# Tree-masked attention kernel: packed key tiles, mask codes via matmul, hand-ordered engine programs and staged V re-layout

A Trainium2 kernel in Tile, reviewed for correctness before it was run.

## The reference

~~~python
import numpy as np
def setup_inputs():
    batch, heads, seq, dim = 8, 12, 512, 64
    depth = int(np.log2(seq))
    return {
        "Q": np.random.randn(batch, heads, seq, dim).astype(np.float32),
        "K": np.random.randn(batch, heads, seq, dim).astype(np.float32),
        "V": np.random.randn(batch, heads, seq, dim).astype(np.float32),
    }
def reference(Q: np.ndarray, K: np.ndarray, V: np.ndarray) -> np.ndarray:
    batch, heads, seq, dim = Q.shape
    scale = 1.0 / np.sqrt(dim)
    mask = np.zeros((seq, seq))
    for i in range(seq):
        mask[i, i] = 1
        parent = i
        while parent > 0:
            parent = (parent - 1) // 2
            mask[i, parent] = 1
    scores = np.einsum('bhqd,bhkd->bhqk', Q, K) * scale
    scores = scores + (1 - mask) * (-1e9)
    weights = np.exp(scores - np.max(scores, axis=-1, keepdims=True))
    weights = weights / (np.sum(weights, axis=-1, keepdims=True) + 1e-10)
    return np.einsum('bhqk,bhkd->bhqd', weights, V).astype(np.float32)
import numpy as _np_drawn
_drawn = setup_inputs
def setup_inputs():
    _np_drawn.random.seed(105976188)
    return _drawn()
~~~

## The kernel

A first version; none has passed the check yet.

The kernel computes softmax attention in which each of 512 heap nodes attends only to itself and its ancestors. Keys are permuted by the PE transpose into one tile of the top 128 nodes plus four tiles that pair each leaf slot with its possible level-7 parents. The mask enters as a small matmul of path codes accumulated under the scores. Head pairs are software-pipelined in a fixed order, with V rows copied ahead of use into two rotating `vts` layouts and loads, copies and stores issued from hand-written per-step programs.

~~~python
from contextlib import ExitStack
import numpy as np
import ml_dtypes
import concourse.bass as bass
import concourse.tile as tile
from concourse import bass_utils, mybir
from concourse._compat import with_exitstack
CODE = 2048.0
CODE_ROWS = 40
NOUT = 22
BEHIND = 48
UNITS = (
    ("A", 0), ("B", 0), ("L", 3), ("L", 1), ("A", 3), ("B", 3),
    ("T", 0), ("T", 3), ("T", 2), ("T", 1),
    ("A", 2), ("B", 2), ("L", 0), ("L", 2), ("A", 1), ("B", 1),
)
ROWS = {"T": 0, "L": 32, "A": 64, "B": 96}
TOP = 6
TILE2 = (0, 12, 10, 2)
SELF = (2, 3, 2, 3)
ORDER = (2, 0, 3, 1)
PLACE = (1, 3, 0, 2)
def _psum_unit(u):
    return 9 * (u % 2) + u // 2
def _slot_layout(t):
    found = sorted((_psum_unit(u), ROWS[kind]) for u, (kind, s) in enumerate(UNITS) if s == t)
    return [r for _, r in found], [u for u, _ in found]
def _nodes(u0):
    return np.concatenate(
        [4 * (ROWS[kind] + np.arange(32)) + t for kind, t in UNITS[u0:u0 + 4]]
    )
def _path(n):
    return [1.0 if c == "1" else -1.0 for c in bin(n + 1)[3:]]
def _mask_codes():
    k1 = np.zeros((64, 128), np.float32)
    q1 = np.zeros((64, 4, 128), np.float32)
    k2 = np.zeros((64, 128), np.float32)
    q2 = np.zeros((64, 4, 128), np.float32)
    def key(codes, row, bits, col, node):
        path = _path(node)
        assert len(path) <= bits
        codes[row:row + len(path), col] = np.array(path) * CODE
        codes[row + bits, col] = -len(path) * CODE
    def query(codes, row, bits, col, node):
        path = _path(node)[:bits]
        codes[(slice(row, row + len(path)),) + col] = path
        codes[(row + bits,) + col] = 1.0
    for c, node in enumerate(_nodes(TOP)):
        key(k1, 0, 7, c, node)
    for t in range(4):
        for c, node in enumerate(_nodes(TILE2[t])):
            key(k2, 10 * t, 9, c, node)
        for p in range(128):
            node = 4 * p + t
            query(q1, 0, 7, (PLACE[t], p), node)
            if p >= 32:
                query(q2, 10 * (SELF[t] if p < 64 else t), 9, (PLACE[t], p), node)
    return np.concatenate([k1, q1.reshape(64, -1), k2, q2.reshape(64, -1)], axis=1)
def _permutations():
    eye = np.eye(128, dtype=np.float32)
    out = [eye[:, r:r + 32] for r in (0, 64, 32, 96)]
    for t in range(4):
        out += [eye[:, r:r + 32] for r in _slot_layout(t)[0]]
    return np.concatenate(out, axis=1)
@with_exitstack
def kernel_body(
    ctx: ExitStack,
    tc: tile.TileContext,
    Q: bass.AP,
    K: bass.AP,
    V: bass.AP,
    out: bass.AP,
):
    nc = tc.nc
    B, H, S, D = Q.shape
    P = nc.NUM_PARTITIONS
    assert S == 512 and D == 64 and P == 128 and (B * H) % 4 == 0
    scale = float(1.0 / np.sqrt(D))
    NH = B * H
    NQ = NH // 4
    NP = 2 * NQ
    KB, VB = 8, 16
    assert NH % VB == 0
    fp32 = mybir.dt.float32
    bf16 = mybir.dt.bfloat16
    AF = mybir.ActivationFunctionType
    ALU = mybir.AluOpType
    Qr = Q.rearrange("b h (p t) d -> p (b h) (t d)", t=4)
    Kr = K.rearrange("b h (p t) d -> p (b h) (t d)", t=4)
    Vr = V.rearrange("b h (p t) d -> p (b h) (t d)", t=4)
    Or = out.rearrange("b h (p t) d -> p (b h) (t d)", t=4)
    perm_dram = nc.inline_tensor(_permutations().astype(ml_dtypes.bfloat16), name="tree_perms")
    code_dram = nc.inline_tensor(
        _mask_codes()[0:CODE_ROWS].astype(ml_dtypes.bfloat16), name="tree_codes"
    )
    ctx.enter_context(tc.manual_schedule())
    consts = ctx.enter_context(tc.tile_pool(name="consts", bufs=1))
    loads = ctx.enter_context(tc.tile_pool(name="loads", bufs=4))
    vloads = ctx.enter_context(tc.tile_pool(name="vloads", bufs=3))
    work = ctx.enter_context(tc.tile_pool(name="work", bufs=4))
    etpool = ctx.enter_context(tc.tile_pool(name="etpool", bufs=3))
    small = ctx.enter_context(tc.tile_pool(name="small", bufs=4))
    opool = ctx.enter_context(tc.tile_pool(name="opool", bufs=NOUT))
    psS = ctx.enter_context(tc.tile_pool(name="psS", bufs=1, space=bass.MemoryType.PSUM))
    psT = ctx.enter_context(tc.tile_pool(name="psT", bufs=1, space=bass.MemoryType.PSUM))
    psO = ctx.enter_context(tc.tile_pool(name="psO", bufs=1, space=bass.MemoryType.PSUM))
    ptile = consts.tile([P, 640], bf16)
    codes = consts.tile([P, 1280], bf16)
    first = {}
    for name, src in (("K", Kr), ("Q", Qr)):
        first[name] = consts.tile([P, 2, 4, D], fp32, name=f"first{name}")
    def first_load(eng, name, src):
        eng.dma_start(
            out=first[name][:, :, :, :].rearrange("p h t d -> p h (t d)"), in_=src[:, 0:2, :]
        )
    first_load(nc.sync, "K", Kr)
    nc.scalar.dma_start(out=ptile[:, :], in_=perm_dram.ap())
    first_load(nc.scalar, "Q", Qr)
    nc.sync.dma_start(out=codes[0:CODE_ROWS, :], in_=code_dram.ap())
    nc.sync.dma_start(out=codes[64:64 + CODE_ROWS, :], in_=code_dram.ap())
    qperm = ptile[:, 0:128]
    perms = [ptile[:, 128 + 128 * t:256 + 128 * t] for t in range(4)]
    k1code = codes[:, 0:128]
    q1code = codes[:, 128:640]
    k2code = codes[:, 640:768]
    q2code = codes[:, 768:1280]
    warm = small.tile([P, 1], fp32, name="warm")
    nc.vector.memset(warm[:, :], 0.0)
    nc.scalar.activation(out=warm[:, :], in_=warm[:, :], func=AF.Exp, scale=scale)
    NV = 2
    NE = 3
    vts, e2s = [], []
    for n in range(NE):
        e2_n = consts.tile([P, 2, 4, 128], bf16, name=f"e2_{n}")
        nc.vector.memset(e2_n[:, :, :, 0:32], 0.0)
        e2s.append(e2_n)
    for n in range(NV):
        vt_n = consts.tile([P, VB, 5, D + 2], bf16, name=f"vt{n}")
        nc.vector.memset(vt_n[:, :, :, D:D + 1], 1.0)
        vts.append(vt_n)
    qsts, ksts, vsts = {}, {}, {}
    qTs, kTs, kqps, obs, ets, ofs = {}, {}, {}, {}, {}, {}
    def load(kept, pool, name, size, src, h0, n):
        b = h0 // size
        if b not in kept:
            kept[b] = pool.tile([P, size, 4, D], bf16, name=name)
        nc.gpsimd.dma_start(
            out=kept[b][:, h0 % size:h0 % size + n, :, :].rearrange("p h t d -> p h (t d)"),
            in_=src[:, h0:h0 + n, :],
        )
    def load_qk(h0, n):
        load(ksts, loads, "kst", KB, Kr, h0, n)
        load(qsts, loads, "qst", KB, Qr, h0, n)
    def load_v(h0, n):
        load(vsts, vloads, "vst", VB, Vr, h0, n)
    def spread_top(o, h0=0, h1=VB):
        for j in range(4):
            nc.gpsimd.tensor_copy(
                out=vts[o % NV][32 * j:32 * j + 32, h0:h1, 0, 0:D],
                in_=vsts[o][0:32, h0:h1, UNITS[TOP + j][1], :],
            )
    def spread_leaves(o, r, h0, h1):
        p = 64 if r else 0
        nc.vector.tensor_copy(
            out=vts[o % NV][p:p + 64, h0:h1, 1 + r:4 + r:2, 0:D],
            in_=vsts[o][64:128, h0:h1, r:3 + r:2, :],
        )
    def spread_l7(o, quad, h0, h1):
        first, slot, step = ((2, 0, 3), (2, 2, -1), (1, 3, -3), (1, 1, 1))[quad]
        src = vsts[o][32:64, h0:h1, slot, :]
        src = bass.AP(
            src.tensor, src.offset, [list(src.ap[0]), list(src.ap[1]), [step * D, 2], [1, D]]
        )
        nc.vector.tensor_copy(
            out=vts[o % NV][32 * quad:32 * quad + 32, h0:h1, first:first + 3:2, 0:D], in_=src
        )
    def transpose_one(dst, i, a, t, units, st, perm):
        step = units[1] - units[0]
        if units[2] - units[1] == step:
            dst = dst[64 * a:64 * a + 64, units[0]:units[3] + 1:step, :]
        else:
            gap = units[2] - units[0]
            dst = dst[64 * a:64 * a + 64, units[0]:units[0] + 2 * gap, :].rearrange(
                "p (x y) c -> p x y c", x=2
            )[:, :, 0:2, :]
        nc.tensor.transpose(
            out=dst, in_=st[2 * i // KB][:, 2 * i % KB + a, t, :], identity=perm
        )
    def transpose(i):
        kqp = psT.tile([P, 2, 32, 32], bf16, name="kqp")
        kqps[i] = kqp
        for t in range(4):
            for a in range(2):
                transpose_one(kqp[:, 0, :, :], i, a, t, _slot_layout(t)[1], ksts, perms[t])
        for x, t in enumerate(ORDER):
            for a in range(2):
                transpose_one(
                    kqp[:, 1, :, :], i, a, t, [2 * x, 2 * x + 1, 2 * x + 9, 2 * x + 10],
                    qsts, qperm,
                )
    def evac(i):
        kq = work.tile([P, 2, 16, 32], bf16, name="kq")
        kTs[i] = kq[:, 0, :, :]
        qTs[i] = kq[:, 1, :, :].rearrange("p (t u) c -> p t (u c)", t=4)
        src = kqps[i][:, :, 0:18, :]
        src = bass.AP(
            src.tensor, src.offset,
            [list(src.ap[0]), [1024, 2], [32, 8], [9 * 32, 2], [1, 32]],
        )
        nc.vector.tensor_copy(
            out=kq[:, :, :, :].rearrange("p k (x y) c -> p k x y c", y=2), in_=src
        )
    def keys(i, a, u):
        return kTs[i][64 * a:64 * a + 64, u:u + 4, :].rearrange("p u c -> p (u c)")
    def scores1(i):
        sp = psS.tile([P, 2, 512], fp32, name="s1")
        for a in range(2):
            nc.tensor.matmul(
                out=sp[:, a, :], lhsT=k1code[64 * a:64 * a + CODE_ROWS, :],
                rhs=q1code[64 * a:64 * a + CODE_ROWS, :], start=True, stop=False,
            )
        for a in range(2):
            nc.tensor.matmul(
                out=sp[:, a, :], lhsT=keys(i, a, TOP),
                rhs=qTs[i][64 * a:64 * a + 64, :, :].rearrange("p t c -> p (t c)"),
                start=False, stop=True,
            )
        et = etpool.tile([P, 2, 4, 128], bf16, name="e1")
        nc.scalar.activation(
            out=et[:, :, :, :].rearrange("p a t c -> p (a t c)"),
            in_=sp[:, :, :].rearrange("p a c -> p (a c)"),
            func=AF.Exp, scale=scale,
        )
        ets[i] = et
    def scores2(i):
        sp = psS.tile([P, 2, 4, 128], fp32, name="s2")
        flat = sp[:, :, :, :].rearrange("p a t c -> p a (t c)")
        for a in range(2):
            nc.tensor.matmul(
                out=flat[:, a, 32:512], lhsT=k2code[64 * a:64 * a + CODE_ROWS, :],
                rhs=q2code[64 * a:64 * a + CODE_ROWS, 32:512], start=True, stop=False,
            )
        for t, lo, hi in ((2, 32, 192), (0, 192, 256), (3, 288, 448), (1, 448, 512)):
            for a in range(2):
                nc.tensor.matmul(
                    out=flat[:, a, lo:hi], lhsT=keys(i, a, TILE2[t]),
                    rhs=qTs[i][64 * a:64 * a + 64, :, :].rearrange("p t c -> p (t c)")[:, lo:hi],
                    start=False, stop=t == 1,
                )
        nc.scalar.activation(
            out=e2s[i % NE][:, :, :, 32:128].rearrange("p a t c -> p (a t) c"),
            in_=sp[:, :, :, 32:128].rearrange("p a t c -> p (a t) c"),
            func=AF.Exp, scale=scale,
        )
    def values(i):
        obs[i] = ob = psO.tile([P, 2, 512], fp32, name="ob")
        e1, e2, vt = ets[i], e2s[i % NE], vts[(2 * i // VB) % NV]
        def product(e, a, t, tile_v, lo=0, hi=128, **flags):
            nc.tensor.matmul(
                out=ob[lo:hi, a, 65 * t:65 * t + 65],
                lhsT=e[:, a, PLACE[t], lo:hi],
                rhs=vt[:, 2 * i % VB + a, tile_v, 0:D + 1],
                **flags,
            )
        for a in range(2):
            for t in range(4):
                product(e1, a, t, 0, start=t == 0, stop=False)
            for t in (2, 3):
                product(e2, a, t, 1 + t, start=False, stop=False)
        for a in range(2):
            for t in (0, 1):
                product(e2, a, t, 1 + SELF[t], 0, 64, start=False, stop=t == 1)
                product(e2, a, t, 1 + t, 64, 128, start=False, stop=t == 1)
    def norm(i):
        q, r = divmod(i, 2)
        if r == 0:
            ofs[q] = opool.tile([P, 4, 4, D], fp32, name="of")
        o4 = obs[i][:, :, 0:260].rearrange("p a (t c) -> p a t c", c=D + 1)
        rec = small.tile([P, 2, 4, 1], fp32, name="rec")
        nc.vector.reciprocal(out=rec[:, :, :, :], in_=o4[:, :, :, D:D + 1])
        nc.vector.tensor_tensor(
            out=ofs[q][:, 2 * r:2 * r + 2, :, :],
            in0=o4[:, :, :, 0:D],
            in1=rec[:, :, :, :].to_broadcast([P, 2, 4, D]),
            op=ALU.mult,
        )
    def store(eng, q, h0=0, n=4):
        eng.dma_start(
            out=Or[:, 4 * q + h0:4 * q + h0 + n, :],
            in_=ofs[q][:, h0:h0 + n, :, :].rearrange("p h t d -> p h (t d)"),
        )
    def pool_program():
        ops = [(load_qk, 2, 2), (load_v, 0, 4), (load_qk, 4, 4), (load_v, 4, 4)]
        ops += [(load_qk, 8, 4), (spread_top, 0, 0, 4), (load_v, 8, 8), (load_qk, 12, 4)]
        ops += [(spread_top, 0, 4, 8), (load_v, 16, 8), (load_qk, 16, 8), (spread_top, 0, 8, 16)]
        ops += [(load_v, 24, 8), (load_qk, 24, 8), (spread_top, 1, 0, 8)]
        ops += [(load_v, 32, 8), (load_v, 40, 8), (spread_top, 1, 8, 16), (load_qk, 32, 8)]
        stored = 0
        for h in range(40, NH, KB):
            ops.append((load_qk, h, KB))
            if h % VB == KB:
                if h + KB + VB <= NH:
                    ops += [(load_v, h + KB, KB), (load_v, h + VB, KB)]
                ops.append((spread_top, h // VB))
            while 4 * stored + 4 + BEHIND <= h + KB:
                ops.append((store, nc.gpsimd, stored))
                stored += 1
        ops += [(store, nc.gpsimd, q) for q in range(stored, NQ - 1)]
        return ops
    def ready(op, i):
        f, args = op[0], op[1:]
        if f is load_qk:
            return 2 * (i + 3) >= args[0] + args[1] - 4 * KB
        if f is load_v:
            return 2 * i >= args[0] + args[1] - 3 * VB
        if f is spread_top:
            return 2 * i >= VB * (args[0] + 1 - NV)
        return 2 * i >= 4 * (args[1] + 1)
    def spread_vector(i):
        todo = []
        if i == 0:
            todo = [(0, k, 0, 4) for k in range(6)]
        elif i == 1:
            todo = [(0, k, 4, 8) for k in range(6)]
        elif i in (2, 3):
            todo = [(0, k, 8, 16) for k in range(3 * i - 6, 3 * i - 3)]
        elif i < 12:
            todo = [(1, k, 8 * (i // 8), 8 * (i // 8) + 8) for k in ((0,), (1, 2), (3,), (4, 5))[i % 4]]
        else:
            o, k = divmod(i + 6, 8)
            if 2 <= o < NH // VB and k < 6:
                todo = [(o, k, 0, VB)]
        for o, part, h0, h1 in todo:
            if part < 4:
                spread_l7(o, part, h0, h1)
            else:
                spread_leaves(o, part - 4, h0, h1)
    program = pool_program()
    def pool(i):
        while program and ready(program[0], i):
            op = program.pop(0)
            op[0](*op[1:])
    idle = consts.tile([P, 512], bf16)
    nc.vector.memset(idle[:, :], 0.0)
    spin = psS.tile([P, 2, 512], fp32, name="s1")
    for _ in range(7):
        nc.tensor.matmul(
            out=spin[:, 0, :], lhsT=idle[:, 0:128], rhs=idle[:, :], start=True, stop=True
        )
    for kept, name, src in ((ksts, "kst", "K"), (qsts, "qst", "Q")):
        kept[0] = loads.tile([P, KB, 4, D], bf16, name=name)
        nc.vector.tensor_copy(out=kept[0][:, 0:2, :, :], in_=first[src][:, :, :, :])
    pool(-1)
    transpose(0)
    evac(0)
    for i in range(NP + 1):
        if i < NP:
            scores1(i)
            scores2(i)
        if i >= 1:
            values(i - 1)
            norm(i - 1)
        for n in ([i + 1] if i < 2 else [3, 4] if i == 2 else [i + 2]):
            if n < NP:
                transpose(n)
                evac(n)
        spread_vector(i)
        pool(i)
        if i == NP - 1:
            store(nc.sync, NQ - 1, 0, 2)
    assert not program
    store(nc.sync, NQ - 1, 2, 1)
    store(nc.scalar, NQ - 1, 3, 1)
_INS = ['Q', 'K', 'V']
_OUTS = [((8, 12, 512, 64), 'float32')]
def kernel(**inputs):
    import numpy as _np
    import concourse.bacc as _bacc
    import concourse.tile as _tile
    from concourse import mybir as _mybir
    from concourse.bass_utils import run_bass_kernel_spmd as _run
    nc = _bacc.Bacc("TRN2", target_bir_lowering=False, num_devices=1)
    arrays, args = {}, []
    for name in _INS:
        a = _np.ascontiguousarray(inputs[name])
        if a.dtype.kind in "iu":
            a = a.astype(_np.int64)
        arrays[f"in_{name}_dram"] = a
        args.append(nc.dram_tensor(f"in_{name}_dram", a.shape, _mybir.dt.from_np(a.dtype), kind="ExternalInput").ap())
    for i, (shape, dtype) in enumerate(_OUTS):
        dt = _mybir.dt.from_np(_np.dtype(dtype))
        args.append(nc.dram_tensor(f"out_{i}_dram", shape, dt, kind="ExternalOutput").ap())
    with _tile.TileContext(nc) as tc:
        kernel_body(tc, *args)
    r = _run(nc, [arrays], core_ids=[0])
    got = tuple(r.results[0][f"out_{i}_dram"] for i in range(len(_OUTS)))
    return got[0]
~~~

## The check

The check is the build for the chip, then a run in the instruction-level simulator with its race detector on. The run must end, and the outputs must be finite and agree with the reference within bounds. The ways it can end:

A. it passes
B. a data race: two accesses to the same memory (SBUF, PSUM or DRAM) that nothing orders, a PSUM bank conflict among them
C. a semaphore race: a wait that different increments can meet, or an increment or clear that is not ordered with a wait and can change what the wait sees
D. deadlock or hang: instructions wait on each other for ever, whether the build finds the cycle, the simulator stops, or the run times out
E. NaN or inf turns up in an output or on the way
F. wrong values: finite, but they differ from the reference by more than the check allows
G. a read of memory that was never written or still holds another tile's data, or an access out of bounds
H. the build refuses the kernel: no space, an operand or instruction that the hardware rules do not allow, or a check of the builder such as low-precision accumulation
I. the chip stops the program with an error

## The review, before the run

**Mask and layout.** A key whose path is a prefix of the query's scores exactly 0. Any other key gets at most -2048, which is -256 after scale, so its exp is 0. Multiples of 2048 up to 9·2048 are exact in bf16. `TILE2` and `SELF` put every self and parent in the tile used: slots 0 and 3 need L1/L3, slots 1 and 2 need L0/L2. Nodes 127, 255 and 511 also work.

**Transposes and evacuation.** Slot positions are {0,3,6,9}, {7,10,13,16}, {4,5,14,15} and {1,2,11,12}. The evacuation AP reads 0..7 and 9..16, all written. All runs are 32 bf16 wide and aligned.

**PSUM.** `s1`, `s2`, `kqp` and `ob` take two banks each, eight in total. In `values`, only `start=t == 0` clears a bank. Later slots find clear bits and overwrite, then accumulate, matching the zero-region rule on the Trainium skill's "PSUM — Partial Sum Buffer" page. In `scores2` the code matmul writes columns 32:512, and exp reads only columns 32:128 of each slot. The unwritten e2 columns are memset once. Safe.

**SBUF.** The pools sum to about 194 KiB, under the 208 KiB usable. Stores 0 and 1 are issued at step 9, long before quads 22 and 23 reuse their slots. The `program` list empties by step 46.

**Slot reuse of `kst`/`qst`.** `2 * (i + 3) >= args[0] + args[1] - 4 * KB` assumes pairs through i+2 are already transposed.
- At i=1 only pairs 0..2 are, yet `load_qk(32, 8)` passes with 8 >= 8. It takes block 0's slot while `transpose(3)` still has to read heads 6 and 7.
- If each engine keeps only its own order, the Pool queue waits for `transpose(3)`, which needs no later Pool work, so there is no cycle.
- If the manual schedule demands slots in whole-program order, the build would report a deadlock. This is the second risk.

**V re-layout (least trusted).** `vts` holds two persistent tiles. Each group `o` of 16 heads needs six vector parts: k=0..3 in `spread_l7` and k=4,5 in `spread_leaves`.
- Group 0 is covered at steps 0..3.
- Group 1 is covered at steps 4..11, eight heads at a time, by `elif i < 12`.
- Later groups use `o, k = divmod(i + 6, 8)`, which places group o at steps 8o-6 to 8o-1. Group 3 gets steps 18..23, and groups 4 and 5 are also complete.
- Group 2 needs steps 10..15, but steps 10 and 11 are taken by the group 1 branch. The final branch first runs at i=12, where divmod(18, 8) = (2, 2). Parts (2, 0) and (2, 1) are never issued.

Quads 0 and 1 of `vts[0]`, indices 2 and 4, therefore still hold V of heads 0..15 when `values(16)` to `values(23)` run. Those rows are L0 and L2 in tile 1, and L3 and L1 in tile 3.

In heads 32..47, leaf queries of slots 1 and 3 (p >= 64) weight a wrong parent V. L queries of slots 1 and 3 weight a wrong self V through `SELF`. The row sums stay right because the ones column is intact, so the output is finite but wrong by a large fraction of its size.

Nothing flags this earlier. The bytes were written and belong to the same constant tile, so neither NaN fill nor the stale-tile check fires, and there is no missing order to call a race.

**Other V timing.** `spread_top(2)` is issued at step 8, after `values(7)`. The `vst` reloads at steps 5, 13 and 21 follow all the emitted readers of the old blocks.

**Smaller risks.** The negative step in the `spread_l7` AP stays inside the tile. The evacuation has four free dims. The normalisation multiplies one PSUM input by one SBUF input. The absent max subtraction is harmless at these score sizes, and bf16 error is small.

Chances: A 3%, B 3%, C 1%, D 17%, E 1%, F 67%, G 3%, H 4%, I 1%.

Forecast: F

## The result

The version gave wrong values.

~~~text
output 0 (8, 12, 512, 64): relative error 1.166e-01 (under 2e-2 is asked for); farthest at (2, 8, 133, 32): -0.7322306036949158 for 2.946802854537964
~~~

## The repair

A later version passed the same check. Against the failing version:

~~~diff
--- before.py
+++ after.py
@@ -8,7 +8,7 @@
 CODE = 2048.0
 CODE_ROWS = 40
 NOUT = 22
-BEHIND = 48
+BEHIND = 64
 UNITS = (
     ("A", 0), ("B", 0), ("L", 3), ("L", 1), ("A", 3), ("B", 3),
     ("T", 0), ("T", 3), ("T", 2), ("T", 1),
@@ -98,7 +98,7 @@
     loads = ctx.enter_context(tc.tile_pool(name="loads", bufs=4))
     vloads = ctx.enter_context(tc.tile_pool(name="vloads", bufs=3))
     work = ctx.enter_context(tc.tile_pool(name="work", bufs=4))
-    etpool = ctx.enter_context(tc.tile_pool(name="etpool", bufs=3))
+    etpool = ctx.enter_context(tc.tile_pool(name="etpool", bufs=4))
     small = ctx.enter_context(tc.tile_pool(name="small", bufs=4))
     opool = ctx.enter_context(tc.tile_pool(name="opool", bufs=NOUT))
     psS = ctx.enter_context(tc.tile_pool(name="psS", bufs=1, space=bass.MemoryType.PSUM))
@@ -128,7 +128,7 @@
     nc.vector.memset(warm[:, :], 0.0)
     nc.scalar.activation(out=warm[:, :], in_=warm[:, :], func=AF.Exp, scale=scale)
     NV = 2
-    NE = 3
+    NE = 4
     vts, e2s = [], []
     for n in range(NE):
         e2_n = consts.tile([P, 2, 4, 128], bf16, name=f"e2_{n}")
@@ -159,19 +159,19 @@
                 out=vts[o % NV][32 * j:32 * j + 32, h0:h1, 0, 0:D],
                 in_=vsts[o][0:32, h0:h1, UNITS[TOP + j][1], :],
             )
-    def spread_leaves(o, r, h0, h1):
+    def spread_leaves(o, r, h0, h1, on_scalar=0):
         p = 64 if r else 0
-        nc.vector.tensor_copy(
+        (nc.scalar.copy if on_scalar else nc.vector.tensor_copy)(
             out=vts[o % NV][p:p + 64, h0:h1, 1 + r:4 + r:2, 0:D],
             in_=vsts[o][64:128, h0:h1, r:3 + r:2, :],
         )
-    def spread_l7(o, quad, h0, h1):
+    def spread_l7(o, quad, h0, h1, on_scalar=0):
         first, slot, step = ((2, 0, 3), (2, 2, -1), (1, 3, -3), (1, 1, 1))[quad]
         src = vsts[o][32:64, h0:h1, slot, :]
         src = bass.AP(
             src.tensor, src.offset, [list(src.ap[0]), list(src.ap[1]), [step * D, 2], [1, D]]
         )
-        nc.vector.tensor_copy(
+        (nc.scalar.copy if on_scalar else nc.vector.tensor_copy)(
             out=vts[o % NV][32 * quad:32 * quad + 32, h0:h1, first:first + 3:2, 0:D], in_=src
         )
     def transpose_one(dst, i, a, t, units, st, perm):
@@ -290,18 +290,20 @@
             in_=ofs[q][:, h0:h0 + n, :, :].rearrange("p h t d -> p h (t d)"),
         )
     def pool_program():
-        ops = [(load_qk, 2, 2), (load_v, 0, 4), (load_qk, 4, 4), (load_v, 4, 4)]
-        ops += [(load_qk, 8, 4), (spread_top, 0, 0, 4), (load_v, 8, 8), (load_qk, 12, 4)]
-        ops += [(spread_top, 0, 4, 8), (load_v, 16, 8), (load_qk, 16, 8), (spread_top, 0, 8, 16)]
-        ops += [(load_v, 24, 8), (load_qk, 24, 8), (spread_top, 1, 0, 8)]
-        ops += [(load_v, 32, 8), (load_v, 40, 8), (spread_top, 1, 8, 16), (load_qk, 32, 8)]
+        ops = [(load_v, 0, 4), (load_qk, 2, 2), (load_qk, 4, 4), (load_v, 4, 4), (spread_top, 0, 0, 4)]
+        ops += [(load_qk, 8, 4), (load_v, 8, 8), (spread_top, 0, 4, 8), (load_qk, 12, 4), (load_qk, 16, 4)]
+        ops += [(spread_top, 0, 8, 16), (load_v, 16, 8), (load_qk, 20, 4), (load_qk, 24, 4), (load_v, 24, 8)]
+        ops += [(spread_top, 1, 0, 8), (load_qk, 28, 4), (load_v, 32, 8), (load_qk, 32, 8), (spread_top, 1, 8, 16)]
+        ops += [(load_v, 40, 8), (load_qk, 40, 8), (spread_top, 2, 0, 8)]
+        ops += [(load_v, 48, 8), (load_v, 56, 8), (load_qk, 48, 8), (spread_top, 2, 8, 16), (load_qk, 56, 8)]
+        ops += [(load_v, 64, 8), (load_v, 72, 8), (spread_top, 3), (load_qk, 64, 8)]
         stored = 0
-        for h in range(40, NH, KB):
+        for h in range(72, NH, KB):
             ops.append((load_qk, h, KB))
-            if h % VB == KB:
-                if h + KB + VB <= NH:
-                    ops += [(load_v, h + KB, KB), (load_v, h + VB, KB)]
-                ops.append((spread_top, h // VB))
+            if h == 72:
+                ops += [(load_v, 80, KB), (load_v, 88, KB), (spread_top, 4)]
+            if h == 88:
+                ops.append((spread_top, 5))
             while 4 * stored + 4 + BEHIND <= h + KB:
                 ops.append((store, nc.gpsimd, stored))
                 stored += 1
@@ -318,14 +320,14 @@
         return 2 * i >= 4 * (args[1] + 1)
     def spread_vector(i):
         todo = []
-        if i == 0:
-            todo = [(0, k, 0, 4) for k in range(6)]
-        elif i == 1:
-            todo = [(0, k, 4, 8) for k in range(6)]
-        elif i in (2, 3):
-            todo = [(0, k, 8, 16) for k in range(3 * i - 6, 3 * i - 3)]
-        elif i < 12:
-            todo = [(1, k, 8 * (i // 8), 8 * (i // 8) + 8) for k in ((0,), (1, 2), (3,), (4, 5))[i % 4]]
+        deal = {
+            9: "1H01", 10: "1H23", 11: "1H45", 13: "2L01", 14: "2L23", 15: "2L45", 16: "2H012",
+            17: "2H345", 18: "3A0", 19: "3A1", 20: "3A2", 21: "3A3", 22: "3A4", 23: "3A5",
+        }
+        if i < 26:
+            for part in deal.get(i, "").split():
+                h0, h1 = {"L": (0, 8), "H": (8, 16), "A": (0, VB)}[part[1]]
+                todo += [(int(part[0]), int(k), h0, h1) for k in part[2:]]
         else:
             o, k = divmod(i + 6, 8)
             if 2 <= o < NH // VB and k < 6:
@@ -335,6 +337,12 @@
                 spread_l7(o, part, h0, h1)
             else:
                 spread_leaves(o, part - 4, h0, h1)
+    def early_copies(h0, n, k0, k1, on_scalar=0):
+        for k in range(k0, k1):
+            if k < 4:
+                spread_l7(h0 // VB, k, h0 % VB, h0 % VB + n, on_scalar)
+            else:
+                spread_leaves(h0 // VB, k - 4, h0 % VB, h0 % VB + n, on_scalar)
     program = pool_program()
     def pool(i):
         while program and ready(program[0], i):
@@ -350,20 +358,30 @@
     for kept, name, src in ((ksts, "kst", "K"), (qsts, "qst", "Q")):
         kept[0] = loads.tile([P, KB, 4, D], bf16, name=name)
         nc.vector.tensor_copy(out=kept[0][:, 0:2, :, :], in_=first[src][:, :, :, :])
-    pool(-1)
-    transpose(0)
-    evac(0)
-    for i in range(NP + 1):
+    act = {
+        "S": lambda i: (scores1(i), scores2(i)), "V": lambda i: (values(i), norm(i)),
+        "T": transpose, "E": evac, "P": pool, "C": early_copies,
+    }
+    for step in (
+        "P-1 T0 C0:4:0:2 E0 C0:4:2:4 S0 C0:4:4:6:1 T1 E1 S1 T2 E2 C4:4:0:4 V0 C4:4:4:6:1 S2 T3 E3 V1 P1",
+        "S3 T4 E4 V2 C8:8:0:3 P3",
+        "S4 C8:8:4:6:1 T5 E5 V3 C8:8:3:4 P4",
+        "S5 T6 E6 V4 C16:8:0:1 P5",
+        "S6 T7 E7 V5 C16:8:1:3 P6",
+        "S7 T8 E8 V6 C16:8:3:5 P7",
+        "S8 T9 E9 V7 C16:8:5:6 T10 E10 P8",
+    ):
+        for word in step.split():
+            act[word[0]](*(int(x) for x in word[1:].split(":")))
+    for i in range(9, NP + 1):
         if i < NP:
             scores1(i)
             scores2(i)
-        if i >= 1:
-            values(i - 1)
-            norm(i - 1)
-        for n in ([i + 1] if i < 2 else [3, 4] if i == 2 else [i + 2]):
-            if n < NP:
-                transpose(n)
-                evac(n)
+        values(i - 1)
+        norm(i - 1)
+        if i + 2 < NP:
+            transpose(i + 2)
+            evac(i + 2)
         spread_vector(i)
         pool(i)
         if i == NP - 1:
~~~

## Which parts matter

Each of these was run through the same check:

- the repair without its part at lines 11 to 11 (from `BEHIND = 48`) of the failing version: passed the check
- the repair without its part at lines 101 to 131 (from `etpool = ctx.enter_context(tc.tile_pool(name="etpool", bufs=3))`) of the failing version: passed the check
- the repair without its part at lines 174 to 304 (from `nc.vector.tensor_copy(`) of the failing version: passed the check
- only the part of the repair at lines 321 to 338 (from `if i == 0:`) of the failing version: read memory that it had not written, or went out of bounds ("RuntimeError: Attempt to read data for sbuf tensor vt0_105 (id: 14) accessed memory that's partially uninitialized")
- the repair without its part at lines 353 to 366 (from `pool(-1)`) of the failing version: read memory that it had not written, or went out of bounds ("RuntimeError: Attempt to read data for sbuf tensor vt0_107 (id: 15) accessed memory that's partially uninitialized")
- only the part of the repair at lines 11 to 11 (from `BEHIND = 48`) of the failing version: gave wrong values, as before

## Why

**The fault.** Each group `o` of 16 heads gets its V rows copied into `vts[o % NV]` by six vector parts, k = 0 to 5. In `spread_vector` the final branch gives part k of group o to the step i with 8o + k = i + 6: `o, k = divmod(i + 6, 8)`. Group 2 therefore needs steps 10 to 15. Steps 4 to 11 belong to an earlier branch, `elif i < 12:`, which issues only group 1.

The final branch first runs at i = 12, where divmod(18, 8) = (2, 2). Parts (2, 0) and (2, 1) are never issued. Groups 3, 4 and 5 start at steps 18, 26 and 34 and are complete.

**What is left behind.** Parts 0 and 1 are `spread_l7` with quad 0 and 1. Their entries `(2, 0, 3), (2, 2, -1)` write partitions 0 to 63 of `vts` indices 2 and 4. `NV = 2` puts group 2 in `vts[0]`, so those places still hold V of heads 0 to 15 when heads 32 to 47 are computed.

By `values`, slot 1 reads index 4 for p < 64 and index 2 for p >= 64, and slot 3 reads index 4 throughout. The rows left stale hold L0 and L2 (index 2) and L3 and L1 (index 4). A query of slot 1 or 3 with p from 32 to 63 thus gets another head's V for itself, and one with p of 64 or more gets it for its parent.

**The message.** The farthest point is (2, 8, 133, 32). Head 2·12 + 8 = 32 is the first of group 2. Query 133 = 4·33 + 1 is slot 1, p = 33, an L1 row that reads its own V from index 4, quad 1.

The size fits too. Affected rows are 16/96 of the heads, half the slots and 96/128 of the p values, which makes 1/16. With roughly even weights over 8 or 9 keys, one wrong V adds about 0.23 of a row's energy. √(0.23/16) is about 0.12, against 1.166e-01. This is an estimate.

Only `0:D` is copied, so the ones column and the row sums stay right. The stale bytes had been written and belong to the same persistent tile, so no uninitialised-memory check fires.

**The repair.** The cure is in lines 321 to 338, where `deal` replaces the overlapping branches. `13: "2L01", 14: "2L23", 15: "2L45", 16: "2H012"` and `17: "2H345"` give group 2 all six parts for both halves. Heads 32 to 39 are finished at step 15, before `values(16)` at step 17. Heads 40 to 47 are finished at step 17, before `values(20)` at step 21. This removes the fault and does not merely silence the check.

`deal` starts at step 9 and drops group 0 and the first half of group 1. Those copies move to the `C` words of the new prologue, lines 353 to 366. Lines 321 to 338 alone, and the repair without lines 353 to 366, both failed with `vt0` "partially uninitialized". The prologue is thus a necessary companion of `deal`, though by the code none of its `C` words writes group 2.

`BEHIND`, the fourth buffers (`etpool`, `NE`), and lines 174 to 304 (the engine choice in `spread_l7` and the pool program) are not the cure: the repair passed without each of them singly. Leaving all three out together was not run. The new parameters and the engine choice in `spread_leaves` serve `early_copies`; they were not run on their own.

A smaller repair would be to keep the old branches and also issue (2, 0, 0, VB) at step 10 and (2, 1, 0, VB) at step 11. By the code, group 0's last reader `values(7)` is issued at step 8, and group 2's loads are issued earlier still. Not run.

## On a chip

The harm would be the same on a chip: the two copies are absent from the program, so the matmuls would weight V rows of heads 0 to 15 and the kernel would finish with finite wrong output. This rests on the kernel's code; no chip run is shown.

## The review in hindsight

The review chose F and named the cause. The deciding step was "The final branch first runs at i=12, where divmod(18, 8) = (2, 2). Parts (2, 0) and (2, 1) are never issued." It came from listing the steps each group needs and setting them against the branch that owns those steps. It then traced the missing parts to quads, indices, heads and query slots. The reported point, head 32 and a level-7 query of slot 1, falls inside the set it predicted. It also gave the right reason why no memory check would stop the run first.

Two things were left loose. It called the stale area "indices 2 and 4" of `vts` and then "tile 1" and "tile 3", two numberings of the same places, which a reader must reconcile through the `1 + t` in `values`. It also said "wrong by a large fraction of its size" without estimating the whole-output error; counting one row in sixteen gives about 0.12, well above the 2e-2 bound.

The slot-order suspicion over `load_qk(32, 8)`, left open at 17 % for D, is closed by the result: the run ended and values were compared.

## What to carry to other kernels

When copies into a rotating buffer are dealt out over loop steps by several `if` ranges and a `divmod`, list every (group, part) pair with the step that issues it and look for pairs whose step falls inside another branch's range. A missing refill of a persistent tile leaves written, finite data from an earlier group, so in the failing run here only the comparison with the reference caught it. When the dealing is rewritten, check that the early groups are still issued somewhere: here the new table without its prologue read uninitialised memory.
